# A change to a kernel

A Trainium2 kernel in raw Bass. Each change is traced through the code before it is run; then its result is given, and at the end why.

## The inputs

From the reference program:

~~~python
D_MODEL = 1024
BATCH = 1
SEQ = 512
DEPTH = 2
EPS = 1e-6
N_MEM = 256
HEAD_DIM = 64
X_HEADS = 4
X_WIDTH = X_HEADS * HEAD_DIM
MIX_WIDTH = D_MODEL
TM_WIDTH = MIX_WIDTH - X_WIDTH
LRU_WIDTH = TM_WIDTH
LRU_BLOCKS = 4
LRU_BLOCK = LRU_WIDTH // LRU_BLOCKS
CONV_WIDTH = 4
LRU_C = 8.0
LRU_IN = 2 * LRU_WIDTH + X_WIDTH
DSA_HEADS = TM_WIDTH // HEAD_DIM
DSA_V_DIM = 128
IDX_HEADS = 4
IDX_DIM = 64
TOPK_MAX = 256
Q_BLOCK = 128
DSA_SIZES = (DSA_HEADS * HEAD_DIM, HEAD_DIM, DSA_V_DIM, IDX_HEADS * IDX_DIM, IDX_DIM, IDX_HEADS, X_WIDTH)
DSA_IN = int(sum(DSA_SIZES))
DSA_SPLITS = tuple(int(c) for c in np.cumsum(DSA_SIZES)[:-1])
REL_BUCKETS = 32
REL_MAX_DIST = 128
N_GROUPS = 4
EXPERTS_PER_GROUP = 8
N_EXPERTS = N_GROUPS * EXPERTS_PER_GROUP
TOP_K_IN_GROUP = 2
D_EXPERT = 512
MOE_BLOCK = 128
N_LRU_LAYERS = (DEPTH + 1) // 2
N_DSA_LAYERS = DEPTH // 2
kernel_name = "hybrid_rglru_dsa_memxattn_hmoe"
~~~

The reference program's inputs, by name, type and shape:

~~~text
x: float32 [1, 512, 1024]
mem: float32 [1, 256, 1024]
norm_mix: float32 [2, 1024]
norm_ffn: float32 [2, 1024]
mem_norm: float32 [2, 1024]
w_mem_kv: float32 [2, 1024, 512]
xq_norm: float32 [2, 64]
xk_norm: float32 [2, 64]
w_out: float32 [2, 1024, 1024]
lru_w_in: float32 [1, 1024, 1792]
lru_conv_w: float32 [1, 4, 768]
lru_conv_b: float32 [1, 768]
lru_w_a: float32 [1, 4, 192, 192]
lru_b_a: float32 [1, 768]
lru_w_x: float32 [1, 4, 192, 192]
lru_b_x: float32 [1, 768]
lru_lambda: float32 [1, 768]
dsa_w_in: float32 [1, 1024, 1540]
dsa_q_norm: float32 [1, 64]
dsa_k_norm: float32 [1, 64]
dsa_w_uv: float32 [1, 12, 128, 64]
rel_bias: float32 [32, 12]
moe_w_group: float32 [2, 1024, 4]
moe_b_group: float32 [2, 4]
moe_w_router: float32 [2, 1024, 32]
moe_b_router: float32 [2, 32]
moe_w_gate: float32 [2, 32, 1024, 512]
moe_w_up: float32 [2, 32, 1024, 512]
moe_w_down: float32 [2, 32, 512, 1024]
~~~

## The kernel

This version passes the check below. Parts that the changes do not touch are left out, as marked.

~~~python
from contextlib import ExitStack
import numpy as np
import concourse.bass as bass
from concourse import mybir
F32 = mybir.dt.float32
BF16 = mybir.dt.bfloat16
I32 = mybir.dt.int32
U32 = mybir.dt.uint32
ALU = mybir.AluOpType
ACT = mybir.ActivationFunctionType
AX = mybir.AxisListType
P = 128
D = 1024
KD = D // P
S = 512
NT = S // P
M = 256
EPS = 1e-6
XH, HD = 4, 64
XW = XH * HD
LRU = D - XW
# ... lines 22 to 28 left out
IH = 4
# ... lines 30 to 38 left out
FE = 512
# ... lines 40 to 62 left out
class Jobs:
    def __init__(self):
        self.number, self.reader, self.before = {}, [], []
        self.count = {"act": 0, "dve": 0}
    def add(self, name, reader):
        self.number[name] = len(self.reader)
        self.reader.append(reader)
        self.count[reader] += 1
        self.before.append(dict(self.count))
    def emptied(self, name):
        n = self.number[name]
# ... lines 74 to 82 left out
def memory_products(L):
    return [f"{L}.memK.0", f"{L}.memK.1", f"{L}.memV.0", f"{L}.memV.1"]
def mixer_steps():
    steps = [("xs", 0), ("params", 0), ("xs", 1), ("bias", 0), ("xs", 2), ("xs", 3), ("gates", 0), ("xs", 4), ("xs", 5),
             ("xq", 0), ("memT", 0), ("xq", 1), ("gates", 1), ("sq.xq", 0), ("sq.xq", 1), ("mem", 0), ("sq.memK", 0),
             ("gate", 0), ("x_logits", 0), ("x_logits", 1), ("gate", 1), ("x_turn", 0), ("x_logits", 2),
             ("gate", 2), ("x_turn", 1), ("x_logits", 3), ("x_value", 0), ("gate", 3), ("x_turn", 2), ("x_value", 1),
             ("gate", 4), ("gate", 5), ("x_turn", 3), ("x_value", 2), ("x_value", 3)]
    return steps
def projections():
    return ["xq.0", "xq.1"] + [f"q.{c}" for c in range(NC)]
def attention_groups():
    early = [(0, 0), (0, 1), (1, 0), (1, 1), (0, 2), (1, 2)]
    return early + [(qb, g) for qb in range(2, NT) for g in range(HEADS // 4)]
# ... lines 97 to 106 stand in the diff
        if L == 0:
            for what, c in mixer_steps():
                if what == "params":
                    j.add("params", "act")
                elif what == "bias":
                    j.add("bias0", "act")
                    j.add("bias1", "act")
# ... lines 114 to 124 left out
                elif what == "sq.memK":
                    j.add("0.sq.memK", "act")
                elif what == "x_logits":
                    for par in range(2):
                        j.add(f"0.xl.{c}.{par}", "act")
                elif what == "x_turn":
                    j.add(f"0.xp.{c}.0", "act")
                    j.add(f"0.xp.{c}.1", "dve")
                elif what == "x_value":
                    j.add(f"0.xo.{c}", "dve")
# ... lines 135 to 141 stand in the diff
            j.add("1.qi.1", "act")
            j.add("1.v.0", "act")
            j.add("1.v.1", "act")
            for qb in range(1, NT):
                for h in range(IH):
                    j.add(f"1.dot.{qb}.{h}", "act")
            def x_logits(t):
# ... lines 149 to 162 left out
            for name in projections():
                j.add(f"1.{name}", "act")
                j.add(f"1.sq.{last}", "act")
# ... lines 166 to 185 left out
            j.add(f"1.sq.{last}", "act")
# ... lines 187 to 210 left out
        j.add(f"{L}.table", "dve")
    return j
def hybrid_trunk(nc, a, out):
    jobs = plan()
    scratch_bias = nc.dram_tensor("scratch_bias", (HEADS, S + P), F32).ap()
    scratch_rep = nc.dram_tensor("scratch_rep", (P, HEADS, S + P), F32).ap()
    scratch_xn = [nc.dram_tensor(f"scratch_xn{L}", (S, D), F32).ap() for L in range(2)]
# ... lines 218 to 220 left out
    with ExitStack() as ctx:
        def sb(name, shape, dt=F32):
            return ctx.enter_context(nc.sbuf_tensor(name, shape, dt))
        def sem(name):
            return ctx.enter_context(nc.semaphore(name))
        UNIT = KD * FE
        AREA = NU * UNIT
        arena = sb("arena", [P, AREA])
        x = sb("x", [P, NT, D])
        xT = sb("xT", [P, KD, S])
        mix = sb("mix", [P, 8, S])
        xn = mix[:, :, :].rearrange("p a b -> p (a b)").rearrange("p (t d) -> p t d", t=NT)
# ... lines 233 to 235 left out
        before = sb("before", [P, P], BF16)
# ... lines 237 to 239 left out
        gains = sb("gains", [P, 6, KD])
        w_route = sb("w_route", [P, KD, R])
        b_route = sb("b_route", [P, 2, R])
        memKT1 = sb("memKT", [P, 2, M])
# ... lines 244 to 259 left out
        ps = ctx.enter_context(nc.psum_tensor("ps", [P, 8, 512], F32))
        def area(at, *shape, dt=F32):
            n = int(np.prod(shape))
            words = n if dt == F32 else n // 2
            v = arena[:, at:at + words]
            if dt != F32:
                v = v.bitcast(dt)
            if len(shape) == 1:
                return v
            names = "abcd"[:len(shape)]
            return v.rearrange(f"p ({' '.join(names)}) -> p {' '.join(names)}", **dict(zip(names[1:], shape[1:])))
        w_out = [area(AREA - KD * D + h * UNIT, KD, D // 2) for h in range(2)]
        start_area = area(AREA - KD * D, 1696)
        w_in1 = area(6 * UNIT, KD, W1 - IH)
        xs = area(0, NC, S + CONV - 1)
        gate_w = area(3092, 2, 2, 3, LB)
        xc = area(5400, NC, S)
        lru = area(8472, 3, 3, S)
        memKT = [area(14104, 2, M), memKT1]
        memV = [area(14616, 2, XW), memV1]
        prm = area(15128, NROW)
        w_xs = area(4 * UNIT, KD, LRU)
        w_xq = area(4 * UNIT + KD * LRU, KD, XW)
        w_gate = area(6 * UNIT, KD, LRU)
        mem = area(AREA - KD * D + 2048, 2, D)
        w_kv = [area(AREA - 4 * D, KD, 2 * XW), area(6 * UNIT, KD, 2 * XW)]
        mem_junk = area(8472, 2, D)
        mixw = mix[:, :, :].rearrange("p a b -> p (a b)")
        memT = [mixw[:, 0:KD * M].rearrange("p (k n) -> p k n", k=KD), area(6 * UNIT + KD * LRU, KD, M)]
# ... lines 289 to 293 left out
        xqT = [area(13080, 2, S), area(5120, 2, S)]
        sqb = [mixw[:, 2048:3072].rearrange("p (a n) -> p a n", a=2), area(6144, 2, S)]
        rsb = [mixw[:, 3072:4096].rearrange("p (a n) -> p a n", a=2), area(7168, 2, S)]
        qT = area(0, NC, S)
        qiT = area(3072, 2, S)
        kT = area(4096, S)
        kiT = area(4608, S)
        T_all = area(8192, HEADS, S)
        v_sb = area(14336, NT, VD)
        w_uv = area(14848, HEADS, HD)
        wi_sb = area(15616, NT, IH)
        w_v = area(0, KD, VD + IH)
        masks = [area(15680 + 32 * q * (q + 1), (q + 1) * P, dt=BF16) for q in range(NT)]
        att = [4 * UNIT, 16320]
        xP_sb = [area(att[0], 3, XH, M), area(att[1] + 3072, 3, XH, M)]
        xPT_sb = [area(att[0] + 3072, 2, 2, S), area(att[1] + 6144, 2, 2, S)]
        P_sb = area(att[1], 3, 4, S)
        PT_sb = area(att[1] + 3 * 4 * S, 2, 4, S)
        vT = area(5 * S, S)
        values_up = w_in1[:, 1:NT + 1, C_K:C_K + HEADS * HD]
        relu = mix[:, 0:3, :]
        score = [None] + [mix[:, 2 + q, :] for q in range(1, NT)]
        xn_ffn = area(5 * UNIT, NT, D)
        rows_junk = area(UNIT, NT, D)
        rows_in = [area(PHYS[u] * UNIT, KD, FE) for u in range(NU)]
        rows_down = [area(PHYS[u] * UNIT, KF, D) for u in range(NU)]
        flatT = xT[:, :, :].rearrange("p a b -> p (a b)")
        tokT = flatT[:, 0:1024].rearrange("p (k n) -> p k n", k=KD)
        onehot = flatT[:, 1024:1280].bitcast(BF16)
        silu = flatT[:, 1280:1792]
        h_sb = flatT[:, 1792:2304]
        hT = flatT[:, 2304:2816].rearrange("p (j n) -> p j n", j=KF)
        flatM = mix[:, :, :].rearrange("p a b -> p (a b)")
        xg = flatM[:, 0:D]
        y_rest = flatM[:, 1024:2048].rearrange("p (c n) -> p c n", c=2)
# ... lines 329 to 344 left out
        ld = {n: sem(f"ld_{n}") for n in ["mem", "x0", "x1", "x2", "x3", "win0", "win1", "win2", "prm", "onehot", "gmix", "gains", "broute", "wkv", "win", "winq", "wing", "wv", "wg",
                                          "wout", "wr", "bias", "wuv", "ovl"]}
        filled = sem("filled")
        emptied = {"act": sem("emptied_act"), "dve": sem("emptied_dve")}
        consts, eps_set = sem("consts"), sem("eps_set")
        act_line, dve_line, pool_line = sem("act_line"), sem("dve_line"), sem("pool_line")
        row_sums = sem("row_sums")
        rows_normed = sem("rows_normed")
# ... lines 353 to 397 left out
        half_psum, half_added = sem("half_psum"), sem("half_added")
        ov_added = [sem(f"ov_added{L}") for L in range(2)]
        stored, restored = sem("stored"), sem("restored")
        def wait_alone(eng, s, value):
            eng.wait_ge(s, value)
            eng.nop(nofuse=True)
        def wait_filled(eng, name):
            eng.wait_ge(filled, jobs.number[name] + 1)
        def wait_emptied(eng, name):
# ... lines 407 to 413 stand in the diff
            def step(self, ins):
                ins.then_inc(self.s, 1)
                self.n += 1
            def settle(self):
                self.eng.wait_ge(self.s, self.n)
            def link(self, ins):
                self.step(ins)
                self.settle()
        rows = {}
        for L in range(2):
            for kind, n in (("mix", NT), ("mem", 2 - 2 * L), ("ffn", NT)):
# ... lines 425 to 427 left out
        for f in ["0.xq.0", "0.xq.1", "0.memK", "1.memK", "1.ki", "1.k"] + [f"1.{n}" for n in projections()]:
            feats[f] = len(feats) + 1
        by_log = ["1.k"] + [f"1.{n}" for n in projections()]
        def rs_view(key):
            return rsb[int(key[0])][:, feats[key] % 2, :]
        uses = [[0] * NU, [len(range(u, 6 * NP, NU)) for u in range(NU)]]
        BANK_GATE, BANK_UP, BANK_Y = 0, 1, 2
        BANK_HT, BANK_XT = 0, (1, 4)
        BANK_TABLE = 7
# ... lines 437 to 442 stand in the diff
        @block.sync
        def _(sp):
            def weights(L, e, kind, u, done, by_block=False):
                if kind < 2 and by_block:
                    src = a["moe_w_gate" if kind == 0 else "moe_w_up"][L, e]
                    sp.dma_start(rows_in[u], src.rearrange("(k p) n -> p k n", p=P)).then_inc(done, 16)
                elif kind < 2:
# ... lines 450 to 463 left out
            for L in range(2):
# ... lines 465 to 515 left out
                for h in range(2):
                    sp.dma_start(w_out[h], a["w_out"][L].rearrange("(c p) n -> p c n", p=P)[:, :, h * D // 2:(h + 1) * D // 2])\
# ... lines 518 to 563 left out
                else:
                    for t in range(NT):
                        sp.wait_ge(half_added, NT * L + t + 1)
# ... lines 567 to 683 left out
        def _(act):
            line = Line(act, act_line)
            for n, name in ((1, "norm_mix"), (0, "mem_norm"), (2, "norm_ffn")):
                act.dma_start(gains[:, n:6:3, :], a[name].rearrange("l (p k) -> p l k", k=KD))\
                   .then_inc(ld["gmix" if n == 1 else "gains"], 16)
            def row_norm(L, kind, n, src, junk, ready):
                for t in range(n):
                    ready(t)
                    k = rows[L, kind, t]
                    c = small[:, k % 8:k % 8 + 1]
                    if k > 8:
                        act.wait_ge(rows_normed, k - 8)
                    line.link(act.activation(junk(t), src(t), ACT.Square, accum_out=c))
                    act.activation(c, c, ACT.Sqrt, bias=eps[:, 0:1], scale=1.0 / D).then_inc(row_sums, 1)
            def raw(L, name, dst, width=512):
                wait_filled(act, f"{L}.{name}")
                act.activation(dst, bank(f"{L}.{name}")[:, 0:width], ACT.Copy).then_inc(emptied["act"], 1)
            def squares(key, dst, jobs_read):
                n = feats[key]
                if n > 2:
                    k2 = [f for f, v in feats.items() if v == n - 2][0]
                    wait_filled(act, k2[0] + ".sq" + k2[1:])
                for jn in jobs_read:
                    wait_emptied(act, jn)
                act.activation(sqb[int(key[0])][:, n % 2, :], dst, ACT.Square).then_inc(sq_ready, 1)
            def roots(key):
                n = feats[key]
                jn = key[0] + ".sq" + key[1:]
# ... lines 712 to 714 left out
                if key in by_log:
                    act.activation(rs_view(key), bank(jn), ACT.Ln, bias=eps[:, 0:1], scale=1.0 / HD).then_inc(emptied["act"], 1)
                    wait_emptied(act, jn)
                    act.activation(rs_view(key), rs_view(key), ACT.Exp, scale=-0.5).then_inc(root_ready, 1)
                else:
                    act.activation(rs_view(key), bank(jn), ACT.Sqrt, bias=eps[:, 0:1], scale=1.0 / HD).then_inc(emptied["act"], 1)
            for L in range(2):
                def mem_ready(t):
                    if t == 0:
                        act.wait_ge(ld["mem"], 16)
                def x_ready(t):
                    if L:
                        act.wait_ge(half_added, NT * (L - 1) + t + 1)
                        act.wait_ge(m["c_added"], NT * (NP * L - 1) + t + 1)
                    else:
# ... lines 730 to 735 stand in the diff
                    name = f"0.xT.{NT - 1}.1"
                    act.wait_ge(ld["gmix"], 16)
                    wait_filled(act, name)
                    for k in range(4):
                        ins = act.activation(xT[:, 4 + k, (NT - 1) * P:S], bank(name)[:, k * P:(k + 1) * P], ACT.Copy,
                                             scale=gains[:, 1, 4 + k:5 + k])
                    ins.then_inc(emptied["act"], 1)
                    row_norm(L, "mem", 2, lambda t: mem[:, t, :], lambda t: mem_junk[:, t, :], mem_ready)
                    act.wait_ge(consts, 1)
                kraw = memKT[L][:, :, :].rearrange("p a b -> p (a b)")
                def memory_raw(ML, i):
                    if i < 2:
                        raw(ML, f"memK.{i}", memKT[ML][:, i, :], M)
                    else:
                        raw(ML, f"memV.{i - 2}", memV[ML][:, i - 2, :], XW)
                if L == 0:
                    def conv_input(c):
                        wait_filled(act, f"0.xs.{c}")
                        act.activation(xs[:, c, CONV - 1:], bank(f"0.xs.{c}"), ACT.Copy).then_inc(emptied["act"], 1)
                    def parameters():
                        wait_filled(act, "params")
                        act.activation(prm[:], bank("params")[:, 0:NROW], ACT.Copy).then_inc(emptied["act"], 1)
# ... lines 758 to 761 left out
                    def position_bias():
                        for h in range(2):
                            wait_filled(act, f"bias{h}")
                            act.activation(bias_rows[:, h * 320:(h + 1) * 320], bank(f"bias{h}")[0:HEADS, 0:320], ACT.Copy).then_inc(emptied["act"], 1)
                        wait_emptied(act, "bias1")
                        act.dma_start(scratch_bias, bias_rows).then_inc(bias_stored, 16)
                    def gate_tanhs(pair):
                        if pair == 0:
                            act.wait_ge(gain_ready, 1)
                        for c in range(3 * pair, 3 * pair + 3):
# ... lines 772 to 775 left out
                            act.activation(b[:, 0, :], bank(f"0.ra.{c}"), ACT.Tanh, bias=small[:, 80 + c:81 + c], scale=0.5).then_inc(emptied["act"], 1)
                            wait_filled(act, f"0.rx.{c}")
                            act.activation(b[:, 2, :], bank(f"0.rx.{c}"), ACT.Tanh, bias=small[:, 86 + c:87 + c], scale=0.5).then_inc(emptied["act"], 1)
# ... lines 779 to 790 left out
                    def root_steps(pair):
                        for c in range(3 * pair, 3 * pair + 3):
                            b = lru[:, c % 3]
                            act.wait_ge(lru_var, c + 1)
                            act.activation(b[:, 1, :], b[:, 1, :], ACT.Sqrt, scale=-1.0).then_inc(lru_root, 1)
                    def gelu(c):
                        wait_filled(act, f"0.gate.{c}")
                        act.activation(mix[:, c, :], bank(f"0.gate.{c}"), ACT.Gelu_apprx_tanh).then_inc(emptied["act"], 1)
# ... lines 799 to 809 left out
                    for q in range(2):
                        raw(0, f"xq.{q}", xqT[0][:, q, :])
                        squares(f"0.xq.{q}", xqT[0][:, q, :], [f"0.xq.{q}"])
                    gate_tanhs(1)
                    decays(1)
                    for q in range(2):
                        roots(f"0.xq.{q}")
                    root_steps(1)
                    for i in range(4):
                        memory_raw(0, i)
                        if i == 1:
# ... lines 821 to 828 stand in the diff
                        act.activation(kiT[h * HD:(h + 1) * HD, :], both_k[0:HD, :], ACT.Copy)
                    for h in range(2):
                        ins = act.activation(kT[h * HD:(h + 1) * HD, :], both_k[HD:P, :], ACT.Copy)
                    ins.then_inc(emptied["act"], 1)
                    squares("1.ki", kiT, ["1.kk"])
                    raw(1, "qi.0", qiT[:, 0, :])
                    roots("1.ki")
                    raw(1, "qi.1", qiT[:, 1, :])
                    for half in range(2):
                        wait_filled(act, f"1.v.{half}")
                        b = bank(f"1.v.{half}")[:, 0:2 * (VD + IH)].rearrange("p (t n) -> p t n", t=2)
                        act.activation(v_sb[:, 2 * half:2 * half + 2, :], b[:, :, 0:VD], ACT.Copy)
                        act.activation(wi_sb[:, 2 * half:2 * half + 2, :], b[:, :, VD:], ACT.Copy,
                                       scale=HD ** -0.5 * IH ** -0.5).then_inc(emptied["act"], 1)
                    for qb in range(1, NT):
                        n = (qb + 1) * P
                        for h in range(IH):
# ... lines 846 to 850 left out
                            act.activation(relu[:, k % 3, 0:n], bank(jn)[:, 0:n], ACT.Relu).then_inc(emptied["act"], 1)
# ... lines 852 to 855 left out
                def x_copy(m_):
# ... lines 857 to 860 left out
                    act.activation(xPT_sb[L][:, m_ % 2, 0, :], bank(jn), ACT.Copy).then_inc(emptied["act"], 1)
                def x_exp(t):
# ... lines 863 to 866 left out
                    for h in range(XH):
                        jn = f"{L}.xl.{t}.{h % 2}"
                        ins = act.activation(b[:, h, :], bank(jn)[:, (h // 2) * M:(h // 2 + 1) * M], ACT.Exp,
                                             bias=soft[:, t % 3, 0, h:h + 1], accum_out=soft[:, t % 3, 1, h:h + 1])
                        if h >= 2:
                            ins.then_inc(emptied["act"], 1)
# ... lines 873 to 894 left out
                else:
                    def feature(name):
                        dst = qT[:, int(name[2:]), :] if name[0] == "q" else xqT[1][:, int(name[3:]), :]
                        raw(1, name, dst)
                        squares(f"1.{name}", dst, [f"1.{name}"])
                    squares("1.k", kT, ["1.kk"])
# ... lines 901 to 931 left out
                if L == 1:
                    for m_, (qb, g) in enumerate(attention_groups()):
                        for s in range(qb + 1):
                            if pt_reader(qb, g, s) == "act":
                                jn = f"1.pt.{qb}.{g}.{s}"
                                wait_filled(act, jn)
                                act.activation(PT_sb[:, m_ % 2, s, :], bank(jn), ACT.Copy).then_inc(emptied["act"], 1)
# ... lines 939 to 944 left out
                        act.activation(mix[:, 2 * g:2 * g + 2, qb * P:(qb + 1) * P],
                                       bank(jn)[:, 0:2 * P].rearrange("p (a n) -> p a n", a=2), ACT.Copy).then_inc(emptied["act"], 1)
                def ffn_ready(t):
                    jn = f"{L}.fT.{t}.0"
                    wait_filled(act, jn)
                    act.activation(xT[:, 0:4, t * P:(t + 1) * P], bank(jn).rearrange("p (k n) -> p k n", k=4), ACT.Copy)\
                       .then_inc(emptied["act"], 1)
# ... lines 952 to 955 left out
                row_norm(L, "ffn", NT, lambda t: x[:, t, :], lambda t: xn_ffn[:, t, :], ffn_ready)
# ... lines 957 to 960 left out
                def silu_of(q, n, part=slice(0, P)):
                    act.wait_ge(q["gate_psum"], n + 1)
                    act.activation(silu[part, :], ps[part, BANK_GATE, :], ACT.Silu).then_inc(q["silu_done"], 1)
                def hidden_out(q, n):
                    act.wait_ge(q["ht_psum"], n + 1)
                    act.activation(hT, ps[:, BANK_HT, :].rearrange("p (j n) -> p j n", j=KF), ACT.Copy).then_inc(q["ht_sbuf"], 1)
                def split(q, n, part=slice(0, P)):
                    for c in range(2):
                        act.wait_ge(q["y_psum"], n * 2 + (1 + c))
                        act.activation(y_hi[part, c, :], ps[part, BANK_Y + c, :], ACT.Copy).then_inc(q["y_high"], 1)
                    for c in range(2):
                        act.wait_ge(q["y_rest"], n * 2 + (1 + c))
                        act.activation(y_mi[part, c, :], y_rest[part, c, :], ACT.Copy).then_inc(q["y_mid"], 1)
                def split_by_half(q, n):
                    for c in range(2):
                        act.wait_ge(q["y_psum"], n * 2 + (1 + c))
                        act.activation(y_hi[:, c, :], ps[:, BANK_Y + c, :], ACT.Copy).then_inc(q["y_high"], 1)
                        act.wait_ge(q["y_rest"], n * 2 + (1 + c))
                        act.activation(y_mi[:, c, :], y_rest[:, c, :], ACT.Copy).then_inc(q["y_mid"], 1)
# ... lines 980 to 999 left out
        @block.tensor
        def _(pe):
            state = {"n": 0}
            def open_bank(name):
                n = jobs.number[name]
                assert n == state["n"], (name, n, state)
                state["n"] += 1
# ... lines 1007 to 1013 stand in the diff
                    ins = pe.matmul(b[part, cols], l, r, start=i == 0, stop=i == len(pairs) - 1)
                if close:
                    ins.then_inc(filled, 1)
                return b
            def transposes(name, src, parts=P, n=4, first=0, step=KD):
                b = open_bank(name)
                for k in range(n):
                    ins = pe.transpose(b[:, k * P:(k + 1) * P], src[:, first + k::step][:, 0:P], ident[:])
                ins.then_inc(filled, 1)
            def norm_sum(key):
                n = feats[key]
                pe.wait_ge(sq_ready, n)
                product(key[0] + ".sq" + key[1:], [(ones_head[:], sqb[int(key[0])][:, n % 2, :])])
            pe.wait_ge(consts, 1)
            for L in range(2):
                def memory_product(ML, i):
                    if i == 0:
                        pe.wait_ge(ld["wkv"], 16 * (ML + 1))
                    if i < 2:
                        product(f"{ML}.memK.{i}", [(w_kv[ML][:, k, i * P:(i + 1) * P], memT[ML][:, k, :]) for k in range(KD)],
                                cols=slice(0, M))
# ... lines 1035 to 1048 stand in the diff
                def project_two(name, columns):
                    b = open_bank(f"{L}.{name}")
                    for k in range(KD):
                        for h, c0 in enumerate(columns):
                            ins = pe.matmul(b[h * HD:(h + 1) * HD, :], w_in1[:, k, c0:c0 + HD], xT[:, k, :],
                                            start=k == 0, stop=k == KD - 1)
                    ins.then_inc(filled, 1)
                if L == 0:
                    def block_gates(pair):
# ... lines 1058 to 1064 left out
                        bs = [[open_bank(f"0.{nm}.{3 * pair + r}") for nm in ("ra", "rx")] for r in range(3)]
# ... lines 1066 to 1078 left out
                else:
                    project_two("kk", (C_KI, C_K))
                    project("qi.0", C_QI)
                    norm_sum("1.ki")
                    project("qi.1", C_QI + P)
                    pe.wait_ge(ld["wv"], 32)
                    for half in range(2):
                        b = open_bank(f"1.v.{half}")
                        for tt in range(2):
                            t = 2 * half + tt
                            for k in range(KD):
                                ins = pe.matmul(b[:, tt * (VD + IH):(tt + 1) * (VD + IH)], xT[:, k, t * P:(t + 1) * P], w_v[:, k, :],
# ... lines 1091 to 1100 left out
                    b = open_bank("1.vT")
# ... lines 1102 to 1111 left out
                def x_turn(m_):
                    pe.wait_ge(x_prob, L * NT + m_ + 1)
                    for mt in range(2):
                        b = open_bank(f"{L}.xp.{m_}.{mt}")
# ... lines 1116 to 1118 left out
                def x_logits(t):
                    if t == 0:
                        pe.wait_ge(feat_normed, max(feats[f"{L}.xq.1"], feats[f"{L}.memK"]))
                    bs = [open_bank(f"{L}.xl.{t}.{par}") for par in range(2)]
                    for h in range(XH):
                        r0 = slice((h % 2) * HD, (h % 2) * HD + HD)
                        ins = pe.matmul(bs[h % 2][:, (h // 2) * M:(h // 2 + 1) * M], xqT[L][r0, h // 2, t * P:(t + 1) * P],
                                        memKT[L][r0, h // 2, :], start=True, stop=True)
                        if h >= 2:
                            ins.then_inc(filled, 1)
                def x_value(m_):
                    b = open_bank(f"{L}.xo.{m_}")
# ... lines 1131 to 1138 left out
                if L == 0:
                    for what, c in mixer_steps():
                        if what == "xs":
                            if c % 2 == 0:
                                pe.wait_ge(ld[f"win{c // 2}"], 16)
                            product(f"0.xs.{c}", [(w_xs[:, k, c * P:(c + 1) * P], xT[:, k, :]) for k in range(KD)])
                        elif what == "xq":
                            pe.wait_ge(ld["winq"], 16)
                            product(f"0.xq.{c}", [(w_xq[:, k, c * P:(c + 1) * P], xT[:, k, :]) for k in range(KD)])
                        elif what == "gate":
                            pe.wait_ge(ld["wing"], 16)
                            product(f"0.gate.{c}", [(w_gate[:, k, c * P:(c + 1) * P], xT[:, k, :]) for k in range(KD)])
                        elif what == "params":
                            pe.wait_ge(ld["prm"], 16 * 14)
                            b = open_bank("params")
# ... lines 1154 to 1161 left out
                        elif what == "sq.xq":
                            norm_sum(f"0.xq.{c}")
# ... lines 1164 to 1172 left out
                        elif what == "sq.memK":
                            norm_sum("0.memK")
# ... lines 1175 to 1180 left out
                else:
                    gs = attention_groups()
                    def logits(n):
# ... lines 1184 to 1192 left out
                        bs = [open_bank(f"1.l.{qb}.{g}.{h}") for h in range(4)]
# ... lines 1194 to 1201 left out
                    norm_sum("1.k")
                    project("xq.1", C_WI + P)
                    norm_sum("1.xq.0")
                    project("q.0", C_Q)
                    norm_sum("1.xq.1")
                    project("q.1", C_Q + P)
                    norm_sum("1.q.0")
# ... lines 1209 to 1211 left out
                    norm_sum("1.q.1")
# ... lines 1213 to 1215 left out
                    norm_sum("1.q.2")
# ... lines 1217 to 1222 left out
                    norm_sum("1.q.3")
# ... lines 1224 to 1229 left out
                    norm_sum("1.q.4")
                    x_turn(3)
                    x_value(2)
                    norm_sum("1.q.5")
                    logits(1)
                    x_value(3)
                    for m_, (qb, g) in enumerate(gs):
                        pe.wait_ge(l_prob, m_ + 1)
                        for s in range(qb + 1):
                            b = open_bank(f"1.pt.{qb}.{g}.{s}")
# ... lines 1240 to 1244 left out
                        b = open_bank(f"1.pv.{qb}.{g}")
# ... lines 1246 to 1265 left out
                for what, t, *half in out_order(L):
                    if what == "out":
# ... lines 1268 to 1272 left out
                        product(f"{L}.out.{t}.{h}", [(mix[:, c, t * P:(t + 1) * P], w_out[h][:, c, :]) for c in range(8)])
# ... lines 1274 to 1280 left out
                    elif what == "rank":
                        b = open_bank(f"{L}.rank.0")
# ... lines 1283 to 1286 left out
                    else:
# ... lines 1288 to 1291 left out
                        product(f"{L}.route.{t}", [(xT[:, k, t * P:(t + 1) * P], w_route[:, k, :]) for k in range(KD)], cols=slice(0, R))
                b_rank = open_bank(f"{L}.rank.1")
                b_first = [open_bank(f"{L}.first.{h}") for h in range(2)]
# ... lines 1295 to 1308 left out
                pe.wait_ge(rows_normed, rows[L, "ffn", NT - 1])
                pe.wait_ge(first_placed, 2 * L + 2)
                for k in range(KD):
                    ins = first_tokens(k, NT - 1)
                    if k % 4 == 3:
                        ins.then_inc(filled, 1)
                def banks_emptied():
                    n = jobs.number[f"{L}.first.1"]
# ... lines 1317 to 1324 stand in the diff
                            ins = pe.matmul(b[:, 0:2 * NE], place_hot[:, k, t].rearrange("p c n -> p (c n)"),
                                            expert_pay[:, k, t].rearrange("p c e -> p (c e)"), start=k + t == 0, stop=k + t == NT)
                    ins.then_inc(filled, 1)
                def tokens_T(s_, n=P):
                    for k in range(KD):
                        ins = pe.transpose(ps[:, BANK_XT[k // 4], (k % 4) * P:(k % 4) * P + n], xg[0:n, k::KD][:, 0:P], ident[0:n, 0:n])
                    ins.then_inc(s_, 1)
                def both(bank, units, s_):
                    for k in range(KD):
                        for e, u in enumerate(units):
                            ins = pe.matmul(ps[e * CAP:(e + 1) * CAP, bank, :], tokT[:, k, e * CAP:(e + 1) * CAP], rows_in[u][:, k, :],
                                            start=k == 0, stop=k == KD - 1)
                    ins.then_inc(s_, 1)
                def hidden_T(s_, n=P):
                    for j in range(KF):
                        ins = pe.transpose(ps[:, BANK_HT, j * P:j * P + n], h_sb[0:n, j::KF][:, 0:P], ident[0:n, 0:n])
                    ins.then_inc(s_, 1)
                def down(units, s_, halves=range(2)):
                    for c in halves:
                        for j in range(KF):
                            for e, u in enumerate(units):
                                ins = pe.matmul(ps[e * CAP:(e + 1) * CAP, BANK_Y + c, :], hT[:, j, e * CAP:(e + 1) * CAP],
                                                rows_down[u][:, j, c * 512:(c + 1) * 512], start=j == 0, stop=j == KF - 1)
                        ins.then_inc(s_, 1)
                def combine(t, s_, part=slice(0, P)):
                    for c in range(2):
                        for q, y in enumerate(y_parts):
                            ins = pe.matmul(ps[:, 4 + 2 * (t % 2) + c, :], onehot[part, t * P:(t + 1) * P], y[part, c, :],
# ... lines 1353 to 1363 left out
                def pair(n, units, times, first=False, second=False):
# ... lines 1365 to 1371 left out
                    if first:
                        banks_emptied()
                        table()
# ... lines 1375 to 1383 left out
                    if first:
# ... lines 1385 to 1387 left out
                        wait_emptied(pe, f"{L}.table")
# ... lines 1389 to 1416 left out
                for c in range(2):
                    pe.wait_ge(m["y_mid"], last * 2 + (1 + c))
                    pe.wait_ge(m["y_low"], last * 2 + (1 + c))
                    for t in range(NT):
                        for q, y in enumerate(y_parts):
                            ins = pe.matmul(ps[:, last_bank(t, c), :], onehot[:, t * P:(t + 1) * P], y[:, c, :],
# ... lines 1423 to 1427 left out
                with pe.If(n_ov > 0):
                    pe.wait_ge(half_added, NT * (L + 1))
# ... lines 1430 to 1452 left out
        def _(dve):
# ... lines 1454 to 1464 left out
            def features_normalise(key, dst, gain):
# ... lines 1466 to 1469 left out
                else:
                    wait_emptied(dve, key[0] + ".sq" + key[1:])
                    line.link(dve.reciprocal(r, r))
                dve.scalar_tensor_tensor(out=dst, in0=dst, scalar=gain, in1=r, op0=ALU.mult, op1=ALU.mult).then_inc(feat_normed, 1)
            def spread_gain(name, dst, g, h, width, last=True):
                wait_filled(dve, name)
                ins = dve.tensor_tensor(dst, bank(name).rearrange("p (k n) -> p k n", k=4)[:, :, 0:width],
                                        gains[:, g, 4 * h:4 * h + 4].unsqueeze(2).to_broadcast([P, 4, width]), ALU.mult)
                ins.then_inc(emptied["dve"] if last else mem_spread, 1)
            one = small[:, 155:156]
            dve.wait_ge(consts, 1)
            for L in range(2):
                def x_rows(t):
                    rows_normalise(L, "mix", (t,), lambda t: x[:, t, :], lambda t: xn[:, t, :])
                def x_spread(t):
                    for h in range(2):
                        if x_reader(L, t, h) == "act":
                            continue
                        spread_gain(f"{L}.xT.{t}.{h}", xT[:, 4 * h:4 * h + 4, t * P:(t + 1) * P], 3 * L + 1, h, P)
                if L == 0:
                    x_rows(0)
                    x_rows(1)
                    dve.wait_ge(ld["gmix"], 16)
                    x_spread(0)
                    for t in range(2, NT):
                        x_rows(t)
                        x_spread(t - 1)
                    x_spread(NT - 1)
# ... lines 1498 to 1506 stand in the diff
                        wait_emptied(dve, f"0.xs.{c}")
                        line.link(dve.tensor_scalar(xc[:, c, :], xs[:, c, 0:S], prm[:, R_CW + c:R_CW + c + 1],
                                                    prm[:, R_CB + c:R_CB + c + 1], ALU.mult, ALU.add))
                        for k in range(1, CONV):
                            r = R_CW + k * NC + c
                            ins = dve.scalar_tensor_tensor(out=xc[:, c, :], in0=xs[:, c, k:k + S], scalar=prm[:, r:r + 1],
                                                           in1=xc[:, c, :], op0=ALU.mult, op1=ALU.add)
# ... lines 1514 to 1547 left out
                memk = memKT[L][:, :, :].rearrange("p a b -> p (a b)")
                if L == 0:
# ... lines 1550 to 1580 left out
                    for mt in range(2):
                        for h in range(2):
                            for ML in (1, 0):
                                spread_gain(f"memT.{mt}.{h}", memT[ML][:, 4 * h:4 * h + 4, mt * P:(mt + 1) * P], 3 * ML, h, P, ML == 0)
                    dve.wait_ge(mem_spread, 4)
                    wait_emptied(dve, "memT.1.1")
                    line.link(dve.tensor_copy(gains[:, 0:6:3, :], prm[:, R_FFN:NROW].rearrange("p (l k) -> p l k", l=2)))
# ... lines 1588 to 1592 left out
                    features_normalise("0.memK", memk, small[:, 152:153])
                else:
                    features_normalise("1.memK", memk, small[:, 153:154])
# ... lines 1596 to 1616 left out
                def x_copy(m_):
# ... lines 1618 to 1621 left out
                    dve.tensor_copy(xPT_sb[L][:, m_ % 2, 1, :], bank(jn)).then_inc(emptied["dve"], 1)
# ... lines 1623 to 1627 left out
                def x_largest(t):
# ... lines 1629 to 1631 left out
                    for par in range(2):
                        nm = soft[:, t % 3, 0, :].rearrange("p (a b) -> p b a", b=2)[:, par, :]
                        ins = dve.tensor_reduce(nm, bank(f"{L}.xl.{t}.{par}").rearrange("p (a n) -> p a n", a=2), AX.X, ALU.max, negate=True)
                        if par:
                            ins.then_inc(x_max, 1)
                def x_out(m_):
                    jn = f"{L}.xo.{m_}"
                    wait_filled(dve, jn)
                    dve.tensor_copy(mix[:, 6:8, m_ * P:(m_ + 1) * P], bank(jn)[:, 0:2 * P].rearrange("p (a n) -> p a n", a=2))\
                       .then_inc(emptied["dve"], 1)
                if L == 0:
                    def gated(c):
                        dve.wait_ge(lru_h, c + 1)
                        wait_emptied(dve, f"0.gate.{c}")
                        dve.tensor_tensor(mix[:, c, :], mix[:, c, :], xs[:, c, 0:S], ALU.mult).then_inc(lru_y, 1)
# ... lines 1647 to 1668 left out
                else:
                    gs = attention_groups()
                    def l_largest(n):
# ... lines 1672 to 1678 left out
                        for h in range(4):
                            jn = f"1.l.{qb}.{g}.{h}"
                            wait_filled(dve, jn)
                            dve.tensor_tensor_reduce(out=P_sb[:, n % 3, h, 0:w], in0=bank(jn)[:, 0:w],
                                                     in1=T_all[:, 4 * g + h, S - w:S], scale=1.0, scalar=-3.0e38,
                                                     op0=ALU.add, op1=ALU.max, accum_out=soft[:, n % 3, 3, h:h + 1])\
                               .then_inc(emptied["dve"], 1)
# ... lines 1686 to 1737 left out
                    for m_, (qb, g) in enumerate(gs):
                        for s in range(qb + 1):
                            if pt_reader(qb, g, s) == "dve":
                                jn = f"1.pt.{qb}.{g}.{s}"
                                wait_filled(dve, jn)
                                dve.tensor_copy(PT_sb[:, m_ % 2, s, :], bank(jn)).then_inc(emptied["dve"], 1)
# ... lines 1744 to 1799 left out
                dve.tensor_tensor(w_route[:], w_route[:], gains[:, 3 * L + 2, :].unsqueeze(2).to_broadcast([P, KD, R]), ALU.mult)\
                   .then_inc(route_scaled, 1)
                for what, t, *half in out_order(L):
                    if what == "out":
# ... lines 1804 to 1807 left out
                        dve.tensor_tensor(xt_, bank(jn), xt_, ALU.add).then_inc(emptied["dve"], 1)
                    elif what == "fT":
                        jn = f"{L}.fT.{t}.1"
                        wait_filled(dve, jn)
                        dve.tensor_copy(xT[:, 4:8, t * P:(t + 1) * P], bank(jn).rearrange("p (k n) -> p k n", k=4))\
                           .then_inc(emptied["dve"], 1)
# ... lines 1814 to 1817 left out
                    elif what == "rank":
                        wait_filled(dve, f"{L}.rank.0")
                        dve.tensor_copy(ranks[:, 0:NT - 1], bank(f"{L}.rank.0")[:, 0:(NT - 1) * NE].rearrange("p (t e) -> p t e", t=NT - 1))\
                           .then_inc(emptied["dve"], 1)
                    elif what == "route":
                        k = rows[L, "ffn", t]
                        wait_filled(dve, f"{L}.route.{t}")
                        dve.scalar_tensor_tensor(out=lg[:, t, :], in0=bank(f"{L}.route.{t}")[:, 0:R], scalar=small[:, 8 + k % 8:9 + k % 8],
                                                 in1=b_route[:, L, :], op0=ALU.mult, op1=ALU.add).then_inc(emptied["dve"], 1)
# ... lines 1827 to 1831 left out
                b = bank(f"{L}.rank.1")[:, 0:2 * NE].rearrange("p (t e) -> p t e", t=2)
                first_slots(NT - 1, NT, b[:, 0:1, 0:2])
                dve.tensor_copy(ranks[:, NT - 1:NT + 1], b).then_inc(emptied["dve"], 1)
                for h in range(2):
                    spread_gain(f"{L}.first.{h}", tokT[:, 4 * h:4 * h + 4, :], 3 * L, h, P)
# ... lines 1837 to 1862 left out
                    if (k, c) != (1, 1):
                        line.link(ins)
                    else:
                        ins.then_inc(placed, 1)
                row = small[:, 24:24 + 2 * NT].rearrange("p (k t) -> p k t", k=2)
                for k in range(2):
                    line.step(dve.scalar_tensor_tensor(out=row[:, k, :], in0=place[k], scalar=float(NE), in1=idf[:, :, k],
                                                       op0=ALU.mult, op1=ALU.add))
# ... lines 1871 to 1877 stand in the diff
                dve.tensor_copy(tabP[HALF[1], 0:NP, 1], tb[HALF[1], NE + 1:2 * NE:2]).then_inc(emptied["dve"], 1)
                line.settle()
                wait_emptied(dve, f"{L}.table")
                NO = (NBLK - 1) * NE
                flag, pos = flag_area[:, 0:NO], pos_area[:, 0:NO]
                f3 = flag.rearrange("p (b e) -> p b e", b=NBLK - 1)
                line.link(dve.tensor_tensor(f3, ranks[:, NT].unsqueeze(1).to_broadcast([P, NBLK - 1, NE]), thr[:].unsqueeze(2).to_broadcast([P, NBLK - 1, NE]), ALU.is_gt))
                line.link(dve.tensor_tensor_scan(pos, flag, flag, 0.0, ALU.add, ALU.max))
# ... lines 1886 to 1899 left out
                def tokens_out(s_psum, val, s_sbuf):
                    dve.wait_ge(s_psum, val)
                    for q in range(2):
                        dve.tensor_tensor(tokT[:, 4 * q:4 * q + 4, :], ps[:, BANK_XT[q], :].rearrange("p (k n) -> p k n", k=4),
                                          gains[:, 3 * L + 2, 4 * q:4 * q + 4].unsqueeze(2).to_broadcast([P, 4, P]), ALU.mult)\
                           .then_inc(s_sbuf, 1)
                def hidden(c, s_, part=slice(0, P)):
                    dve.scalar_tensor_tensor(out=h_sb[part, :], in0=ps[part, BANK_UP, :], scalar=c[part, 1:2], in1=silu[part, :],
# ... lines 1908 to 1910 left out
                def split(q, n, part=slice(0, P)):
                    for c in range(2):
                        dve.wait_ge(q["y_high"], n * 2 + (1 + c))
                        dve.tensor_tensor(y_rest[part, c, :], ps[part, BANK_Y + c, :], y_hi[part, c, :], ALU.subtract).then_inc(q["y_rest"], 1)
# ... lines 1915 to 1917 left out
                def add_tile(t, s_):
                    b = 4 + 2 * (t % 2)
                    dve.tensor_tensor(x[:, t, :], ps[:, b:b + 2, :].rearrange("p a n -> p (a n)"), x[:, t, :], ALU.add).then_inc(s_, 1)
# ... lines 1921 to 1943 left out
                def last_split(n):
                    def rest(c):
                        dve.wait_ge(m["y_high"], n * 2 + (1 + c))
                        dve.tensor_tensor(y_rest[:, c, :], ps[:, BANK_Y + c, :], y_hi[:, c, :], ALU.subtract).then_inc(m["y_rest"], 1)
# ... lines 1948 to 1950 left out
                    def add(t, c):
                        if c == 0:
                            dve.wait_ge(half_psum, NT * L + t + 1)
                        else:
                            dve.wait_ge(m["c_psum"], n * NT + t + 1)
                        xh = x[:, t, c * 512:(c + 1) * 512]
                        dve.tensor_tensor(xh, ps[:, last_bank(t, c), :], xh, ALU.add).then_inc((half_added, m["c_added"])[c], 1)
# ... lines 1958 to 1977 left out
                with dve.If(n_ov > 0):
                    dve.wait_ge(half_added, NT * (L + 1))
# ... lines 1980 to 2000 left out
def kernel(**inputs):
# ... lines 2002 to 2009 left out
    out = nc.dram_tensor("out", (1, S, D), F32, kind="ExternalOutput").ap()
# ... lines 2011 to 2013 left out
~~~

## The check

Each version is built for the chip and then run in the instruction-level simulator with its race detector on. The run must end, and the outputs must be finite and agree with the reference within bounds. A version can fail by a data race, a semaphore race, a deadlock, NaN or inf, wrong values, a read of memory that it has not written, or a refusal by the build. The simulator fills memory that was never written with NaN and refuses most reads of bytes that still belong to an earlier tile.

## Change 1, to the kernel above

~~~diff
--- before.py
+++ after.py
@@ -97,10 +97,12 @@
 def pt_reader(qb, g, s):
     return "act" if (s + g) % 2 else "dve"
 def x_reader(L, t, h):
-    return "act" if (L, t, h) == (0, NT - 1, 1) else "dve"
+    return "act" if (L, t, h) in ((0, NT - 1, 1), (1, NT - 2, 1), (1, NT - 1, 1)) else "dve"
 def plan():
     j = Jobs()
     for L in range(2):
+        if L:
+            j.add("1.sq.memK", "act")
         for t in range(NT):
             for h in range(2):
                 j.add(f"{L}.xT.{t}.{h}", x_reader(L, t, h))
@@ -135,7 +137,6 @@
                 else:
                     j.add(f"0.{what}.{c}", "act")
         else:
-            j.add("1.sq.memK", "act")
             j.add("1.kk", "act")
             j.add("1.qi.0", "act")
             j.add("1.sq.ki", "act")
@@ -407,7 +408,7 @@
             who, n = jobs.emptied(name)
             eng.wait_ge(emptied[who], n)
         def bank(name):
-            return ps[:, jobs.number[name] % 8, :]
+            return ps[:, placed_at.get(name, jobs.number[name] % 8), :]
         class Line:
             def __init__(self, eng, s):
                 self.eng, self.s, self.n = eng, s, 0
@@ -437,6 +438,8 @@
         def last_bank(t, c):
             n = jobs.number[f"1.xT.{t}.0"]
             return (n + (c + n) % 2) % 8
+        placed_at = {"0.table": BANK_TABLE, "1.table": BANK_TABLE, "1.sq.memK": last_bank(NT - 1, 0)}
+        assert last_bank(NT - 1, 0) == jobs.number[f"1.xT.{NT - 1}.0"] % 8
         assert sorted(last_bank(t, c) for t in range(NT) for c in range(2)) == list(range(8))
         assert all(last_bank(t, c) % 2 == c for t in range(NT) for c in range(2)) and BANK_Y % 2 == 0
         block = ctx.enter_context(nc.Block())
@@ -730,6 +733,8 @@
                         act.wait_ge(ld[f"x{t}"], 16)
                 if L == 0:
                     act.wait_ge(eps_set, 1)
+                if L:
+                    squares("1.memK", memKT[1][:, :, :].rearrange("p a b -> p (a b)"), ["1.memK.1"])
                 act.activation(small[:, 254:255], eps[:, 0:1], ACT.Sqrt)
                 row_norm(L, "mix", NT, lambda t: x[:, t, :], lambda t: (rows_junk if L else xn)[:, t, :], x_ready)
                 if L == 0:
@@ -821,8 +826,14 @@
                             squares("0.memK", kraw, ["0.memK.1"])
                     roots("0.memK")
                 else:
-                    squares("1.memK", kraw, ["1.memK.1"])
                     roots("1.memK")
+                    for t in (NT - 2, NT - 1):
+                        name = f"1.xT.{t}.1"
+                        wait_filled(act, name)
+                        for k in range(4):
+                            ins = act.activation(xT[:, 4 + k, t * P:(t + 1) * P], bank(name)[:, k * P:(k + 1) * P], ACT.Copy,
+                                                 scale=gains[:, 3 * L + 1, 4 + k:5 + k])
+                        ins.then_inc(emptied["act"], 1)
                     wait_filled(act, "1.kk")
                     both_k = bank("1.kk")
                     for h in range(2):
@@ -1007,7 +1018,7 @@
                 if n >= 8:
                     who = jobs.reader[n - 8]
                     pe.wait_ge(emptied[who], jobs.before[n - 8][who])
-                return ps[:, n % 8, :]
+                return bank(name)
             def product(name, pairs, cols=slice(0, 512), part=slice(0, P), close=True, b=None):
                 b = open_bank(name) if b is None else b
                 for i, (l, r) in enumerate(pairs):
@@ -1035,14 +1046,18 @@
                     else:
                         product(f"{ML}.memV.{i - 2}", [(memT[ML][:, k, (i - 2) * P:(i - 1) * P], w_kv[ML][:, k, XW:2 * XW])
                                                        for k in range(KD)], cols=slice(0, XW))
+                if L:
+                    pe.wait_ge(half_added, NT * L)
+                    norm_sum("1.memK")
                 for t in range(NT):
                     pe.wait_ge(rows_normed, rows[L, "mix", t])
+                    if L and t == NT - 1:
+                        wait_emptied(pe, "1.sq.memK")
                     for h in range(2):
                         transposes(f"{L}.xT.{t}.{h}", xn[:, t, :], first=4 * h)
                 wait_emptied(pe, f"{L}.xT.{NT - 1}.0")
                 wait_emptied(pe, f"{L}.xT.{NT - 1}.1")
                 if L:
-                    norm_sum("1.memK")
                     pe.wait_ge(ld["win"], 32)
                 def project(name, c0, width=P):
                     product(f"{L}.{name}", [(w_in1[:, k, c0:c0 + width], xT[:, k, :]) for k in range(KD)])
@@ -1317,8 +1332,7 @@
                     for who in ("act", "dve"):
                         pe.wait_ge(emptied[who], jobs.before[n][who])
                 def table():
-                    open_bank(f"{L}.table")
-                    b = ps[:, BANK_TABLE, :]
+                    b = open_bank(f"{L}.table")
                     pe.wait_ge(placed, L + 1)
                     for k in range(2):
                         for t in range(NT):
@@ -1498,9 +1512,15 @@
                     rows_normalise(L, "mem", range(2), lambda t: mem[:, t, :], lambda t: mem[:, t, :])
                     dve.wait_ge(ld["gains"], 32)
                 else:
-                    for t in range(NT):
-                        x_rows(t)
-                    for t in range(NT):
+                    def x_spread_half(t, h):
+                        spread_gain(f"1.xT.{t}.{h}", xT[:, 4 * h:4 * h + 4, t * P:(t + 1) * P], 3 * L + 1, h, P)
+                    x_rows(0)
+                    x_rows(1)
+                    x_spread_half(0, 0)
+                    x_rows(2)
+                    x_spread_half(0, 1)
+                    x_rows(3)
+                    for t in range(1, NT):
                         x_spread(t)
                 if L == 0:
                     def convolve(c):
@@ -1871,7 +1891,7 @@
                 line.settle()
                 dve.tensor_copy(dest[:], row).then_inc(routed, 1)
                 wait_filled(dve, f"{L}.table")
-                tb = ps[:, BANK_TABLE, :]
+                tb = bank(f"{L}.table")
                 for h in range(2):
                     dve.tensor_scalar(tabP[HALF[h], 0:NP, 0], tb[HALF[h], h:NE:2], NOTOK, None, ALU.add).then_inc(tab_ready, 1)
                 line.step(dve.tensor_copy(tabP[HALF[0], 0:NP, 1], tb[HALF[0], NE:2 * NE:2]))
~~~

### Trace

1. The hunks, in order.
   - `x_reader`: layer-1 jobs `xT.2.1` and `xT.3.1` move to ACT.
   - `plan`: job `1.sq.memK` moves from after to before the eight layer-1 `xT` jobs.
   - `bank()`: reads a new `placed_at` table, which puts both `table` jobs in bank 7 and `1.sq.memK` in `last_bank(3, 0)`, with an assert.
   - ACT: `squares("1.memK", ...)` moves to the start of layer 1, before `row_norm`. After `roots("1.memK")`, ACT copies two halves into `xT`.
   - PE: `open_bank` returns `bank(name)`. `norm_sum("1.memK")` moves before the layer-1 transposes, behind `half_added >= 4`. At t=3 there is a wait for `1.sq.memK` to be emptied.
   - `table()` and the DVE read of it go through `bank()`.
   - DVE: `x_rows` and the spreads of layer 1 interleave.

2. Numbering. Does the new assert hold? It needs an even number for `1.xT.3.0`. Parts of `plan` are left out. Counting from the reader code, layer 0 has 8 xT, 6 xs, 1 params, 2 bias, 12 ra/rx, 2 xq, 4 memT, 2 sq.xq, 8 memory products, 1 sq.memK, 6 gate, 8 xl, 8 xp, 4 xo, 8 out, 8 fT, 4 route, 2 rank, 2 first and 1 table. That is 97. So `1.sq.memK` is job 97, `1.xT.0.0` is 98 and `1.xT.3.0` is 104, which is even, and `last_bank(3,0)` is 0. On this count the assert holds.

3. Bank ownership. Jobs 98 to 105 use banks 2,3,4,5,6,7,0,1. `last_bank(t,0)` gives 2,4,6,0 and `last_bank(t,1)` gives 3,5,7,1, so each t meets exactly its own two banks. Transposes of t wait `rows_normed`, which follows ACT's `x_ready(t)` waits on `half_added` and `c_added`; those adds have read the banks. Job 106 (`1.kk`) keeps its old number.

4. Bank 0 has two layer-1 users, 97 and 104. The generic guard for 104 looks at job 96 (`0.table`), not 97. The added `wait_emptied(pe, "1.sq.memK")` at t=3 closes that. Before 97, PE waits `half_added >= 4`, so DVE has read the last c=0 half out of bank 0.

5. The moved c=1 banks: t=0 now lands in bank 3, which is also `BANK_Y + 1`. PE waits `y_mid` and `y_low` for c=1 before the t loop, and `y_mid` follows `y_rest`, which is DVE's read of bank 3. That reuse is ordered. Bank 5 or 7 was read by the same `add_tile` instructions as 4 or 6, which the c=0 matmuls already needed; the waits placed before those are left out.

6. Is there a deadlock around the early job? ACT runs squares, the four `row_norm` rows, then `roots`. PE runs `norm_sum`, transposes 0 to 2, then waits for `roots`. Of layer 1's work `roots` needs only `filled` from `norm_sum`, and `row_norm` needs no transposes of layer 1. DVE normalises all four rows before it needs `xT.1`; its only spreads before that are of t=0. No cycle appears.

7. Counts on `emptied`. ACT increments in the order sq.memK, xT.2.1, xT.3.1, kk, which is the plan order. DVE takes 0.0, 0.1, 1.0, 1.1, 2.0, 3.0, also in order. ACT writes chunks 4 to 7 of `xT` for t=2,3 and DVE the rest, so these are disjoint. PE waits both `xT.3.0` and `xT.3.1` before projecting. `gains` column 4 was loaded under `ld["gmix"]`, on which ACT waited in layer 0.

8. Which bytes does the moved `squares` write? `UNIT` is 8*512 = 4096 words. `sqb[1]` is `area(6144, 2, S)`, words 6144 to 7167. From the printed order, feature `1.memK` is number 4, slot 0: words 6144 to 6655. Could a last MoE down matmul still be reading weights in that unit? ACT issues its layer-0 splits earlier on its queue, and the last one waits `y_psum` for c=1, raised after those matmuls. That closes for the printed path; part of the final sequence is left out.

9. Who writes words 6144 to 6655 next? Layer 1's `row_norm` uses `rows_junk = area(UNIT, NT, D)`, words 4096 to 8191, with 1024 words per row. Row t=0 writes 4096 to 5119, t=1 writes 5120 to 6143, t=2 writes 6144 to 7167 and t=3 writes 7168 to 8191. So the Square of row 2 covers the whole of slot 0 (slot 1 would be covered as well). Formerly `squares` ran on ACT after all four rows, so the junk was dead. Now the junk write follows the squares, and PE reads the squares in between through `sqb[int(key[0])][:, n % 2, :]` in `norm_sum`.

10. Does anything hold ACT's row 2 until PE has read? `squares` increments `sq_ready`, which orders ACT before PE only. The waits on ACT before `junk(2)` are these.
    - `x_ready(2)`: `half_added >= 3` and `c_added >= 4*(NP-1)+3`. The latter follows the c=1 combine matmul for t=2. On PE's queue `norm_sum` stands after the combine for t=3 and after `pe.If`, so this proves nothing about `norm_sum`.
    - `rows_normed >= k - 8`: row numbers in layer 1 mix are about 11 to 14, so the wait asks for 3 to 6, reached in layer 0.
    - `line.link`: ACT's own semaphore.
    
    The first ACT wait on the result, `wait_filled` for `1.sq.memK`, can come only in `roots`, after all four rows. PE's own waits, `half_added >= 4` and `sq_ready`, do not hold ACT back.

11. Is there an accidental order through PE? The Trainium skill's architecture page says engines run in parallel and synchronize only through semaphores. PE may be late at the `If` while ACT runs row 2. The matmul read of 6144 to 6655 and the ACT write of 6144 to 7167 are therefore unordered. In practice the matmul may well come first and leave the values right, but the pair remains a write-after-read with no edge.

12. Remaining places. `rsb[1]` at 7168 overlaps junk row 3, but `roots` writes it later on ACT after the settled Square. Feature `1.ki` uses the squares slot later still. The table accesses keep bank 7 as before.

13. Weighing: the bank numbering, reader counts and wait cycles hold on what is printed. The unordered overlap of `rows_junk` row 2 with `sqb[1]` slot 0 exists on every run and is what the race detector is expected to report first. Wrong values would follow only on a schedule where ACT overtakes PE. The forecast is a data race in SBUF.

Verdict before the run: it fails with a data race (chance of passing: 6 in 100).

### Result

The version failed with a data race.

~~~text
RaceCondition: Single-core race (core 0)
WRITE(arena) without proper synchronization with prior op READ(arena) which is PE instruction #1869, but this WRITE is only synchronized with PE instructions through #1865.
Prior Instruction I-4049 :  PE Matmult wait:S[emptied_dve]>=34 out=[dt.float32@ps_set:[[4096, 128], [1, 512]]] in=[dt.float32@arena_set+6144:[[40960, 128], [1, 512]], dt.float32@ones_head_set:[[128, 128], [1, 128]]] start_tensor_calc=True stop_tensor_calc=True tile_size=(128, 128) tile_position=(0, 0)  update:S[filled]++1
Current Instruction I-1521 : ACT Activation wait:S[rows_normed]>=5 out=[dt.float32@arena_set+6144:[[40960, 128], [1, 1024]], dt.float32@small_set+5:[[256, 128], [1, 1]]] in=[dt.float32@x_set+2048:[[4096, 128], [1, 1024]], 0, 1, 0] func=ActivationFunctionType.Square  update:S[act_line]++1
~~~

## Trying a fix

Steps 9 and 10 found it: PE #1869 is the `norm_sum("1.memK")` read at arena+6144; the ACT Square with `small` column 5 is row 2, covered only through PE #1865. Row 2 needs a `filled` wait; rows 0 and 1 end below 6144.

~~~diff
--- before.py
+++ after.py
@@ -730,4 +730,6 @@
                         act.wait_ge(half_added, NT * (L - 1) + t + 1)
                         act.wait_ge(m["c_added"], NT * (NP * L - 1) + t + 1)
+                        if t == 2:
+                            wait_filled(act, "1.sq.memK")
                     else:
                         act.wait_ge(ld[f"x{t}"], 16)
~~~

The wait puts the row 2 Square after the PE read, and row 3 follows it on ACT. PE needs for that product only `half_added`, `sq_ready` and layer-0 bank releases, none of which waits for row 2, so no cycle arises. Later `filled` increments follow the counted one on PE. The remaining risk is a second fault in the moved spreads or in left-out waits on banks. Chance of passing: 84 in 100.

The patched version passed the check.

The pass confirms that the wait removes the reported race and brings no deadlock; the patched version was not run on a chip. The argument of the try that no cycle arises rests partly on left-out lines, such as most of the `pe.If(n_ov > 0)` block that stands before that product on PE; the pass supports it. It cures the fault and keeps the whole change. It gives up the overlap of ACT's rows 2 and 3 with a late `norm_sum("1.memK")`. "Row 2 needs a `filled` wait" is too strong: by the code, junk kept off words 6144 to 6655 would do as well.

## Why change 1 failed

The rule comes from the message: a write must be ordered after the earlier read of the same bytes, on another engine too. `sq_ready` orders ACT before PE only. The earlier kernel was protected because `squares` followed all four rows on ACT, each settled by `line.link`.

The Trainium skill's architecture page says engines synchronize only through semaphores and calls unsynced concurrent access a real hazard. A chip could overwrite the squares before PE reads them (not run).

The trace in hindsight. The forecast was right. Steps 9 and 10 decided it, and they hold.

Step 4's "Bank 0 has two layer-1 users, 97 and 104" is false: later jobs whose numbers divide by 8, such as 112 on its count, land there too. Step 12's "`1.ki` uses the squares slot later still" is false for slot 0: `1.ki` is feature 5, so it takes slot 1, words 6656 to 7167. Neither touches the verdict.

Steps 2, 5 and 8 rested partly on left-out lines. The PE output at offset 0 of `ps` agrees with step 2's bank 0, and `emptied_dve>=34` is compatible with its count. The patched version's pass supports the deadlock and bank steps in the simulator.

To carry over. When a producer and its cross-engine reader are moved ahead of other work, recheck every scratch area that the work writes, junk outputs included. Find a wait that leads from the reader back to each overlapping write.
